# A change to a kernel

A Trainium2 kernel in Tile for eight cores. Each change is traced through the code before it is run; then its result is given, and at the end why.

## The inputs

From the reference program:

~~~python
D_MODEL = 1024
BATCH = 1
SEQ = 1024
DEPTH = 2
N_MIXERS = 2
N_LAYERS_A = (DEPTH + N_MIXERS - 1) // N_MIXERS
N_LAYERS_B = DEPTH // N_MIXERS
LRU_WIDTH = D_MODEL
LRU_HEADS = 4
LRU_HEAD_DIM = LRU_WIDTH // LRU_HEADS
CONV_WIDTH = 4
LRU_C = 8.0
MIN_RAD = 0.9
MAX_RAD = 0.999
POOL_WINDOWS = (2, 4, 8, 16)
POOL_GROUPS = len(POOL_WINDOWS)
POOL_GROUP_DIM = D_MODEL // POOL_GROUPS
D_FF = 4 * D_MODEL
N_MOD = 6
EPS = 1e-6
kernel_name = "hybrid_rglru_multiscale_pool_adaln"
_drawn_inputs = setup_float32
def setup_float32(seed: int = 0) -> dict:
    key = jax.random.key(0)
    ks = jax.random.split(key, 26)
    f32 = jnp.float32
    nrm = lambda k, shape, s: (jax.random.normal(k, shape, f32) * s)
    d, w, hd, na, nb = D_MODEL, LRU_WIDTH, LRU_HEAD_DIM, N_LAYERS_A, N_LAYERS_B
    rad = jnp.sqrt(jax.random.uniform(ks[15], (na, w), f32, MIN_RAD ** 2, MAX_RAD ** 2))
    return {
        "x": nrm(ks[0], (BATCH, SEQ, d), 1.0),
        "c": nrm(ks[1], (BATCH, d), 1.0),
        "w_mod": nrm(ks[2], (DEPTH, d, N_MOD * d), 0.5 * d ** -0.5),
        "b_mod": nrm(ks[3], (DEPTH, N_MOD * d), 0.02),
        "norm_mix_g": 1.0 + nrm(ks[4], (DEPTH, d), 0.05),
        "norm_ffn_g": 1.0 + nrm(ks[5], (DEPTH, d), 0.05),
        "lru_w_y": nrm(ks[6], (na, d, w), d ** -0.5),
        "lru_b_y": nrm(ks[7], (na, w), 0.02),
        "lru_w_in": nrm(ks[8], (na, d, w), d ** -0.5),
        "lru_b_in": nrm(ks[9], (na, w), 0.02),
        "lru_conv_w": nrm(ks[10], (na, CONV_WIDTH, w), CONV_WIDTH ** -0.5),
        "lru_conv_b": nrm(ks[11], (na, w), 0.02),
        "lru_w_a": nrm(ks[12], (na, LRU_HEADS, hd, hd), hd ** -0.5),
        "lru_b_a": nrm(ks[13], (na, LRU_HEADS, hd), 0.02),
        "lru_w_x": nrm(ks[14], (na, LRU_HEADS, hd, hd), hd ** -0.5),
        "lru_b_x": nrm(ks[16], (na, LRU_HEADS, hd), 0.02),
        "lru_lambda": jnp.log(rad) - jnp.log1p(-rad),
        "lru_w_out": nrm(ks[17], (na, w, d), w ** -0.5),
        "lru_b_out": nrm(ks[18], (na, d), 0.02),
        "pool_w": nrm(ks[19], (nb, POOL_GROUPS, POOL_GROUP_DIM, POOL_GROUP_DIM), POOL_GROUP_DIM ** -0.5),
        "pool_scale": 1.0 + nrm(ks[20], (nb, d), 0.1),
        "ffn_w1": nrm(ks[21], (DEPTH, d, D_FF), d ** -0.5),
        "ffn_w2": nrm(ks[22], (DEPTH, D_FF, d), D_FF ** -0.5),
        "final_norm_g": 1.0 + nrm(ks[23], (d,), 0.05),
    }
def setup_float32(seed=0):
    import zlib
    import numpy as np
    out = dict(_drawn_inputs(seed))
    spreads = {}
    factors = {'norm_mix_g': 3.223,
     'lru_b_y': 8.0,
     'lru_b_in': 5.359,
     'lru_conv_b': 5.288,
     'lru_b_a': 8.0,
     'lru_b_x': 8.0,
     'lru_b_out': 8.0,
     'norm_ffn_g': 3.31,
     'pool_scale': 3.232}
    for name, (base, spread) in spreads.items():
        noise = np.random.default_rng([zlib.crc32(name.encode()), seed]).standard_normal(out[name].shape)
        drawn = base * np.exp(spread * noise) if base else spread * noise
        out[name] = __import__('jax').numpy.asarray(drawn.astype(out[name].dtype))
    for name, factor in factors.items():
        out[name] = (out[name] * factor).astype(out[name].dtype)
    return out
def setup_inputs():
    return {k: jnp.asarray(v).astype(jnp.bfloat16) for k, v in setup_float32(0).items()}
~~~

## The kernel

This version passes the check below. Parts that the changes do not touch are left out, as marked.

~~~python
import numpy as np
import ml_dtypes
from concourse import mybir
import concourse.bass as bass
from concourse.libnrt import get_dma_mask_from_physical, logical_to_physical_core_id, PhysicalAddress
F32 = mybir.dt.float32
BF = mybir.dt.bfloat16
ALU = mybir.AluOpType
ACT = mybir.ActivationFunctionType
EPS = 1e-6
WINS = (2, 4, 8, 16)
def input_shard_spec():
    h = "hbm"
    return {
        "lru_w_y": (None, None, h), "lru_w_in": (None, None, h),
        "lru_b_y": (None, h), "lru_b_in": (None, h),
        "lru_conv_w": (None, None, h), "lru_conv_b": (None, h),
        "lru_w_a": (None, h, None, None), "lru_w_x": (None, h, None, None),
        "lru_b_a": (None, h, None), "lru_b_x": (None, h, None),
        "lru_lambda": (None, h), "lru_w_out": (None, h, None),
        "ffn_w1": (None, None, h), "ffn_w2": (None, h, None),
    }
# ... lines 23 to 48 left out
def kernel(tc, ins, outs):
    nc = tc.nc
    out = outs[0]
    POOL = mybir.EngineType.Pool
    EO = {POOL, mybir.EngineType.PE, mybir.EngineType.Activation, mybir.EngineType.DVE}
# ... lines 54 to 61 left out
    with es:
# ... lines 63 to 68 left out
        V, S, G, PE = nc.vector, nc.scalar, nc.gpsimd, nc.tensor
        def mm(name="mm"):
            return pp.tile([128, 512], F32, name=name, tag="mm")
        def sm(name="sm"):
            return ps.tile([128, 512], F32, name=name, tag="sm")
        def T(shape, dt, name, tag=None):
            return cp.tile(shape, dt, name=name, tag=tag or name)
        SYNC = mybir.DependencyInfo(mybir.DependencyClass.Sync, mybir.DependencyReason.DATA)
        issued = []
        pace = [4]
        def load(dst, src):
            i = nc.sync.dma_start(out=dst, in_=src)
            if len(issued) >= pace[0]:
                tc.add_manual_dep(i.ins, issued[-pace[0]], SYNC, reason="load pacing")
            issued.append(i.ins.name)
            return i
        def load_split(dst, src, n):
            k = dst.shape[1] // n
            for i in range(n):
                load(dst[:, i * k:(i + 1) * k], src[:, i * k:(i + 1) * k])
# ... lines 89 to 97 left out
        dum = T([128, 1], F32, "dum")
        V.memset(dum[:], 1.0)
        ones = T([128, 128], BF, "ones")
        V.memset(ones[:], 1.0)
        def table(func):
            S.activation(dum[:], dum[:], func)
        lamr = T([4, 128], BF, "lamr")
        S.dma_start(out=lamr[:], in_=ins["lru_lambda"].rearrange("l (t p) -> (l t) p", p=128))
        crow = T([8, 128], BF, "crow")
        nc.sync.dma_start(out=crow[:], in_=ins["c"][0, :].rearrange("(t p) -> t p", p=128))
        wm1 = T([128, 8, 256], BF, "wm1")
        wmv = ins["w_mod"].rearrange("l (k p) e -> l p k e", p=128)
        for i in range(2):
            load(wm1[:, 4 * i:4 * i + 4, :], wmv[0, :, 4 * i:4 * i + 4, bass.ds(pid * 256, 256)])
        gmr = T([16, 128], BF, "gmr")
        nc.sync.dma_start(out=gmr[:], in_=ins["norm_mix_g"].rearrange("l (t p) -> (l t) p", p=128))
        xtt = T([128, 2, 1024], BF, "xtt")
        xt = [xtt[:, i] for i in range(2)]
# ... lines 116 to 122 left out
        cst = T([128, 32], F32, "cst")
        nc.sync.dma_start(out=cst[:], in_=cst_d[bass.ds(pid, 1), :, :].rearrange("r p c -> (r p) c"))
        prmA = T([24, 128], BF, "prmA")
        prmB = T([44, 128], BF, "prmB")
        def rows_load(tile, srcs):
            a = 0
            for n, src in srcs:
                G.dma_start(out=tile[a:a + n, :], in_=src)
                a += n
# ... lines 132 to 138 left out
        def load_w1(l, hfs=(0, 1)):
            if hfs[0] == 0:
                w1[l] = wp.tile([128, 8, 2048], BF, name=f"w1_{l}", tag="wff")
            v = ins["ffn_w1"][l].rearrange("(k p) f -> p k f", p=128)
            for hf in hfs:
                for i in range(8):
                    load(w1[l][:, i, hf * 1024:(hf + 1) * 1024], v[:, i, hf * 1024:(hf + 1) * 1024])
        def load_w2(l, lo, hi):
            if lo == 0:
                w2[l] = wp.tile([128, 16, 1024], BF, name=f"w2_{l}", tag="wff")
            v = ins["ffn_w2"][l].rearrange("(k p) f -> p k f", p=128)
            for i in range(lo, hi):
                load(w2[l][:, i:i + 1], v[:, i:i + 1])
        idb = T([128, 128], BF, "idb")
        V.tensor_copy(idb[:], idf[:])
        wps0 = [None]
        def warm(n):
            w_ = sm("warm")
            for i in range(n):
                PE.matmul(w_[:, 0:128], lhsT=ones[:], rhs=ones[:], start=True, stop=True)
        with tc.collective(replica_groups=[list(range(8))],
# ... lines 160 to 219 left out
            wmm = wp.tile([128, 8, 1280], BF, name="wmm", tag="wff")
# ... lines 221 to 248 left out
            def halo_tr():
                for d in range(8):
                    PE.transpose(hxb[:, d, :], xh[:, d * 128:(d + 1) * 128], idb[0:4, 0:4])
            def halo_st():
                for d in range(8):
                    PE.matmul(hsp[:, 0:4], lhsT=ones[:], rhs=hsq[:, d, :], start=d == 0, stop=d == 7)
# ... lines 255 to 260 left out
            def rt_tr(i):
                for d in range(8):
                    rtb = rts[d // 4][:].bitcast(BF).rearrange("p (a c) -> p a c", a=4)
                    PE.transpose(rtb[:, d % 4, i * 128:(i + 1) * 128], xt[i][:, d * 128:(d + 1) * 128], idb[:])
            rt_tr(0)
            halo_tr()
            S.copy(hxs[:], hxb)
            S.activation(hsq[:], hxb, ACT.Square)
            rt_tr(1)
            halo_st()
# ... lines 271 to 285 left out
            def ht_tr(i):
                for d in (0, 4, 1, 5, 2, 6, 3, 7):
                    PE.transpose(htb[d // 4][:, d % 4, i * 128:(i + 1) * 128], xn[i][:, d * 128:(d + 1) * 128], idb[:])
# ... lines 289 to 293 left out
            V.tensor_copy(gm[:], gmp[:].bitcast(BF)[:, 0:16])
            hxn = T([128, 8, 4], F32, "hxn")
            V.tensor_tensor(hxn[:], hxs[:], hst[:].unsqueeze(1).broadcast_to([128, 8, 4]), ALU.mult)
            dg = T([128, 16, 128], BF, "dg")
            def diag(q):
                V.tensor_scalar(dg[:, q, :], idb[:], PA[:, 4 + q:5 + q], None, ALU.mult)
            warm(14)
            mt1 = T([128, 16], F32, "mt1")
            V.tensor_copy(mt1[:].rearrange("p (r a) -> p r a", a=2), mtp[:, 0:16].rearrange("p (a r) -> p r a", a=2))
            A0 = T([128, 8], F32, "A0")
            V.scalar_tensor_tensor(out=A0[:], in0=mt1[:, 8:16], scalar=1.0, in1=gm[:, 0:8], op0=ALU.add, op1=ALU.mult)
            hT = T([128, 8, 260], BF, "hT")
            hx = T([128, 8, 4], F32, "hx")
# ... lines 307 to 314 left out
            PA = T([128, 24], F32, "PA")
# ... lines 316 to 318 left out
            for q in (0, 4, 8, 12, 1, 5, 9, 13):
                diag(q)
            xr = T([128, 4, 260], BF, "xr")
            for fp in range(2):
                xp = [mm("xin") for _ in range(2)]
                for ki, k in enumerate((0, 4, 1, 5, 2, 6, 3, 7)):
                    for a in range(2):
                        f = 2 * fp + a
                        PE.matmul(xp[a][:, 0:260], lhsT=win[:, k, f * 128:(f + 1) * 128], rhs=hT[:, k, :], start=ki == 0, stop=ki == 7)
                f = 2 * fp
                S.activation(xr[:, f, :], xp[0][:, 0:260], ACT.Identity, bias=PA[:, f:f + 1])
                V.tensor_scalar(xr[:, f + 1, :], xp[1][:, 0:260], PA[:, f + 1:f + 2], None, ALU.add)
                V.tensor_scalar(xr[:, f:f + 2, 0:4], xr[:, f:f + 2, 0:4], cst[:, 24:25], None, ALU.mult)
                if fp == 0:
                    ppb = sm("ppb")
                    PE.transpose(ppb[:].bitcast(BF)[:, 0:44], prmB[:], idb[0:44, 0:44])
                    PB = T([128, 44], F32, "PB")
                    V.tensor_copy(PB[:], ppb[:].bitcast(BF)[:, 0:44])
                    bah = T([128, 8], F32, "bah")
                    V.tensor_scalar(bah[:], PB[:, 0:8], 0.5, None, ALU.mult)
                    kps = sm("kps")
                    PE.transpose(kps[:, 0:4], ll[:], idf[0:4, 0:4])
                    k2 = T([128, 4], F32, "k2")
                    V.tensor_scalar(k2[:], kps[:, 0:4], 4.0, None, ALU.mult)
                    for q in (2, 6, 10, 14, 3, 7, 11, 15):
                        diag(q)
            ygp = []
            def wy_mm(f):
                p_ = mm("yg")
                for k in range(8):
                    PE.matmul(p_[:, 0:256], lhsT=wy[:, k, f * 128:(f + 1) * 128], rhs=hT[:, k, 4:260], start=k == 0, stop=k == 7)
                ygp.append(p_)
            xc = T([128, 4, 256], BF, "xc")
            def conv(f):
                p_ = mm("cv") if f < 2 else sm("cv2")
                for k in range(4):
                    PE.matmul(p_[:, 0:256], lhsT=dg[:, k * 4 + f, :], rhs=xr[:, f, 1 + k:257 + k], start=k == 0, stop=k == 3)
                V.tensor_scalar(xc[:, f, :], p_[:, 0:256], PA[:, 20 + f:21 + f], None, ALU.add)
# ... lines 357 to 359 left out
            av = thr
            tl = T([128, 4, 256], F32, "tl")
            uu = thi
            snd = T([128, 8], F32, "snd")
            def gate(f):
                hh, jt = f // 2, f % 2
                p_ = mm("gate")
                for g, w in enumerate((wa, wx)):
                    for it in range(2):
                        PE.matmul(p_[:, g * 256:g * 256 + 256], lhsT=w[:, 2 * hh + it, jt * 128:(jt + 1) * 128],
                                  rhs=xc[:, 2 * hh + it, :], start=it == 0, stop=it == 1)
                S.activation(thr[:, f, :], p_[:, 0:256], ACT.Tanh, bias=bah[:, f:f + 1], scale=0.5, accum_out=thsum[:, f:f + 1])
                S.activation(thi[:, f, :], p_[:, 256:512], ACT.Tanh, bias=bah[:, 4 + f:5 + f], scale=0.5)
            def gate_v(f):
                V.tensor_scalar(thr[:, f, :], thr[:, f, :], 1.0, k2[:, f:f + 1], ALU.add, ALU.mult)
                V.scalar_tensor_tensor(out=uu[:, f, :], in0=thi[:, f, :], scalar=1.0, in1=xc[:, f, :], op0=ALU.add, op1=ALU.mult)
            def head(hh):
                hs_ = slice(2 * hh, 2 * hh + 2)
                S.activation(tl[:, hs_, :], thr[:, hs_, :], ACT.Tanh, scale=-0.5)
                S.activation(av[:, hs_, :], thr[:, hs_, :], ACT.Exp)
            def head_u(hh):
                hs_ = slice(2 * hh, 2 * hh + 2)
                V.scalar_tensor_tensor(out=uu[:, hs_, :], in0=av[:, hs_, :], scalar=1.0, in1=uu[:, hs_, :], op0=ALU.add, op1=ALU.mult)
            for f in range(3):
                conv(f)
            gate(0)
            conv(3)
            gate_v(0)
            gate(1)
            gate_v(1)
            gate(2)
            gate_v(2)
            head(0)
            gate(3)
            gate_v(3)
            head(1)
# ... lines 396 to 401 left out
            P_ = T([128, 4, 256], BF, "P_", tag="xn1")
            def prods(f):
                V.tensor_tensor_scan(P_[:, f, :], av[:, f, :], zcol[:].broadcast_to([128, 256]), 1.0, ALU.mult, ALU.add)
# ... lines 405 to 408 left out
            def mod_mm(q0, n):
                mp = sm("mp")
                for q in range(n):
                    for k in range(8):
                        PE.matmul(mp[:, q:q + 1], lhsT=wmm[:, k, (q0 + q) * 128:(q0 + q + 1) * 128], rhs=condT[:, k:k + 1], start=k == 0, stop=k == 7)
                return mp
            def mod_rows(q0, n, bias, rows, sem, mp):
                if q0 == 0:
                    ms = T([128, n], F32, f"ms{q0}")
                    V.tensor_copy(ms[:], mp[:, 0:n])
                    prods(1)
                else:
                    ms = mp
                mt = sm("mt")
# ... lines 423 to 427 left out
            for hh in range(2):
                S.activation(tl[:, 2 * hh:2 * hh + 2, :], tl[:, 2 * hh:2 * hh + 2, :], ACT.Sqrt)
            mod_rows(0, 4, bm2, rows2, sems[2], mod_mm(0, 4))
            warm(46)
            G.tensor_tensor(uu[:, 1, :], uu[:, 1, :], tl[:, 1, :], ALU.mult)
            G.tensor_tensor(uu[:, 3, :], uu[:, 3, :], tl[:, 3, :], ALU.mult)
            V.tensor_tensor(uu[:, 0, :], uu[:, 0, :], tl[:, 0, :], ALU.mult)
            G.tensor_tensor(uu[:, 2, :], uu[:, 2, :], tl[:, 2, :], ALU.mult)
            for f in (0, 1, 3, 2):
                V.tensor_tensor_scan(tl[:, f, :], av[:, f, :], uu[:, f, :], 0.0, ALU.mult, ALU.add)
            V.tensor_copy(snd[:, 4:8].unsqueeze(2), tl[:, :, 255:256])
            pt = sm("pt")
            PE.transpose(pt[0:8, 0:128], snd[:], idf[:])
            prow = T([8, 128], F32, "prow")
            gl = T([128, 4, 256], BF, "gl", tag="gl")
            for f in range(4):
                S.activation(gl[:, f, :], ygp[f][:, 0:256], ACT.Gelu_apprx_tanh, bias=PB[:, 8 + f:9 + f])
            V.tensor_copy(prow[:], pt[0:8, 0:128])
            V.tensor_tensor(tl[:, 0, :], tl[:, 0, :], gl[:, 0, :], ALU.mult)
            inc = cc.remote_dma_broadcast_einops(pfx[:], prow[:], remote_sem=sems[1], repeat="R q p -> S (R q) p")
            cc.wait_inc(sems[1], inc, acquire=[pfx[:]])
            prods(2)
            prods(3)
            for f in range(4):
                G.tensor_tensor(P_[:, f, :], P_[:, f, :], gl[:, f, :], ALU.mult)
                if f == 0:
                    G.tensor_tensor(tl[:, 1, :], tl[:, 1, :], gl[:, 1, :], ALU.mult)
            table(ACT.Sqrt)
            qr_f = T([128, 8, 256], BF, "qr_f", tag="xtt")
            qr_l = T([128, 2, 1024], BF, "qr_l", tag="wm1")
            zh = T([16, 1024], BF, "zh")
            ev = T([128, 8, 1024], BF, "ev", tag="ev")
            mp2 = sm("mp2")
            PE.transpose(mp2[:, 0:32], rows2[:], idf[0:32, 0:32])
            warm(20)
            mt2 = T([128, 32], F32, "mt2")
            V.tensor_copy(mt2[:], mp2[:, 0:32])
# ... lines 465 to 467 left out
            def ffn_mod(l, sc, sh):
                V.scalar_tensor_tensor(out=Af[l][:], in0=sc, scalar=1.0, in1=PB[:, 12 + 8 * l:20 + 8 * l], op0=ALU.add, op1=ALU.mult)
                V.tensor_copy(shb[l][:], sh)
            ffn_mod(0, scf0, shf0)
            gbo = T([128, 8], F32, "gbo")
            V.scalar_tensor_tensor(out=gbo[:], in0=gtm0, scalar=0.5, in1=PB[:, 28:36], op0=ALU.mult, op1=ALU.mult)
            gth = T([128, 8], F32, "gth")
            V.tensor_scalar(gth[:], gtm0, 0.5, None, ALU.mult)
            for f in range(2, 4):
                V.tensor_tensor(tl[:, f, :], tl[:, f, :], gl[:, f, :], ALU.mult)
            for i in range(4):
                G.memset(ev[:, 2 * i:2 * i + 2, :].bitcast(F32), 0.0)
            G.memset(qr_l[:].bitcast(F32), 0.0)
            pb = sm("pb")
            PE.transpose(pb[:, 0:64], pfx[:], idf[0:64, 0:64])
            warm(16)
            pbv = pb[:, 0:64].rearrange("p (r q) -> p q r", q=8)
            Am = T([128, 4, 8], F32, "Am")
            Em = T([128, 4, 8], F32, "Em")
            def cb(a, b):
                return cst[:, a:b].unsqueeze(1).broadcast_to([128, 4, 8])
# ... lines 489 to 492 left out
            V.tensor_tensor_scan(hin[:].rearrange("p q r -> p (q r)"), Am[:].rearrange("p q r -> p (q r)"),
                                 Em[:].rearrange("p q r -> p (q r)"), 0.0, ALU.mult, ALU.add)
            yv = T([128, 4, 256], BF, "yv", tag="xn0")
            def yvf(f):
                V.scalar_tensor_tensor(out=yv[:, f, :], in0=P_[:, f, :], scalar=hin[:, f, 7:8], in1=tl[:, f, :], op0=ALU.mult, op1=ALU.add)
            for f in range(4):
                yvf(f)
            loc = [sems[7]]
            def sibling(arm, dst, src, sem):
                peer = int(arm) ^ 1
                pa = PhysicalAddress.from_phys(peer)
                mask = get_dma_mask_from_physical(int(arm), peer)
                cc.remote_dma(dst, src, remote_sem=sem, local_sem=loc[0], pid=pa.pnc, routing_id=pa.rid, dma_engine_mask=mask)
            def pair_send(dst, src, sem):
                for arm in tc.SwitchCoreId([POOL], n=128):
                    sibling(arm, dst, src, sem)
                cc.wait_inc(sem, 16, acquire=[dst])
# ... lines 510 to 514 left out
            def wop(d):
                o = (d % 4) // 2 * 256
                return wps[2 * (d // 4) + d % 2][:, o:o + 256]
            for fs_, ds_ in (((0,), range(8)), ((1,), range(8)), *(((2, 3), (d,)) for d in range(8))):
              for d in ds_:
                for f in fs_:
                    PE.matmul(wop(d), lhsT=wout[:, f, d * 128:(d + 1) * 128],
                              rhs=yv[:, f, :], start=(f == 0 and d % 4 < 2), stop=f == 3, skip_group_check=True)
            x1 = T([128, 8, 256], F32, "x1")
            def qmd(d):
                src = wop(d)
                if d % 2 == 0:
                    return S.activation(qm[:, d, :], src, ACT.Identity, scale=gth[:, d:d + 1], bias=gbo[:, d:d + 1])
                else:
                    return V.tensor_scalar(qm[:, d, :], src, gth[:, d:d + 1], gbo[:, d:d + 1], ALU.mult, ALU.add)
            for i in range(4):
                qmd(2 * i)
                qlast = qmd(2 * i + 1)
# ... lines 533 to 538 left out
            S.copy(mp1[:], mp1p[:, 0:6])
            warm(16)
            V.tensor_copy(xA[:, :, 256:257], shb[0][:].unsqueeze(2))
            def norm_x(d, l):
                S.activation(xA[:, d, 0:256], x1[:, d, :], ACT.Copy, scale=Af[l][:, d:d + 1])
            def norm_sq(d, c=0):
                if d < 4:
                    G.tensor_tensor(sqb[:, d, c:256], x1[:, d, c:256], x1[:, d, c:256], ALU.mult)
                elif d < 6:
                    V.tensor_tensor(sqb[:, d, c:256], x1[:, d, c:256], x1[:, d, c:256], ALU.mult)
                else:
                    S.activation(sqb[:, d, c:256], x1[:, d, c:256], ACT.Square)
            us = T([128, 16, 256], BF, "us", tag="wout")
            cv = [T([128, 16], F32, f"cv{l}") for l in range(2)]
            mses = [None]
            def ffn_up(l, extra=None):
                s_ = rot.tile([128, 256], F32, name="s_", tag="s_", bufs=1)
                NG = 5
                grp = [mm("up") for _ in range(NG)]
                stp = sm("stp")
                def stat(k):
                    PE.matmul(stp[:, 0:256], lhsT=ones[:], rhs=sqb[:, k, :], start=k == 0, stop=k == 1)
                V.tensor_tensor(sqb[:, 0:2, :], sqb[:, 0:2, :], sqb[:, 2:4, :], ALU.add)
                V.tensor_tensor(sqb[:, 4:6, :], sqb[:, 4:6, :], sqb[:, 6:8, :], ALU.add)
                V.tensor_tensor(sqb[:, 0:2, :], sqb[:, 0:2, :], sqb[:, 4:6, :], ALU.add)
                pend = []
                def second():
                    while pend:
                        f, t_ = pend.pop()
                        if f % 2:
                            S.activation(t_[:], t_[:], ACT.Relu)
                            S.activation(us[:, f, :], t_[:], ACT.Square)
                        else:
                            V.scalar_tensor_tensor(out=us[:, f, :], in0=t_[:], scalar=0.0, in1=t_[:], op0=ALU.max, op1=ALU.mult)
                def evac(f, p_):
                    S.copy(cv[l][:, f:f + 1], p_[:, 256:257])
                    t_ = rot.tile([128, 256], BF, name="t_", tag="t_", bufs=3)
                    V.scalar_tensor_tensor(out=t_[:], in0=s_[:], scalar=cv[l][:, f:f + 1], in1=p_[:, 0:256], op0=ALU.mult, op1=ALU.add)
                    second()
                    pend.append((f, t_))
                for k in range(8):
                    for f in range(NG):
                        PE.matmul(grp[f][:, 0:257], lhsT=w1[l][:, k, f * 128:(f + 1) * 128], rhs=xA[:, k, 0:257], start=k == 0, stop=k == 7)
                    if k == 7:
                        stat(0)
                        stat(1)
                mse = rot.tile([128, 256], F32, name="mse", tag="mse", bufs=1)
                mses[0] = mse
                V.tensor_scalar(mse[:], stp[:, 0:256], 1.0 / 1024, EPS, ALU.mult, ALU.add)
                S.activation(s_[:], mse[:], ACT.Sqrt)
                for f in range(NG):
                    evac(f, grp[f])
                for f in range(NG, 16):
                    p_ = mm("up2")
                    for k in range(8):
                        PE.matmul(p_[:, 0:257], lhsT=w1[l][:, k, f * 128:(f + 1) * 128], rhs=xA[:, k, 0:257], start=k == 0, stop=k == 7)
                    evac(f, p_)
                    if extra is not None:
                        extra(f)
                second()
                return mse
        gbc = T([128, 1024], BF, "gbc", tag="xh")
        bandG = T([128, 4, 256], BF, "bandG", tag="xn1")
        bandA = T([128, 4, 256], BF, "bandA", tag="xn2")
        bfx = T([128, 4, 32], BF, "bfx")
        wpl = T([128, 8, 256], BF, "wpl")
        issued.append(qlast.ins.name)
        pace[0] = 1
        load_w2(0, 0, 1)
        pace[0] = 4
        load_w2(0, 1, 16)
        with tc.collective(replica_groups=[list(range(8))], shared_outs=[rows3[:], qr_f[:], qr_l[:], zh[:], ev[:]], sems=24) as cc1:
            cc = cc1
# ... lines 612 to 617 left out
                V.tensor_tensor(x1[:, d, :], x1[:, d, :], qr_m[d // 2][:, d % 2, :], ALU.add)
                norm_x(d, 0)
            load(gbc[:], ins["final_norm_g"][:].partition_broadcast(128))
            load(bandG[:], band_d[:, :, :])
            load(bfx[:], first_d[bass.ds(pid, 1), :, :, :].rearrange("r p g c -> (r p) g c"))
            load(wpl[:], ins["pool_w"][0].rearrange("g (i p) j -> p (g i) j", p=128))
            load_w1(1)
            for d in range(8):
                norm_sq(d)
            mt3 = T([128, 48], F32, "mt3")
            shm1, scm1, gtm1, shf1, scf1, gtf1 = (mt3[:, 8 * i:8 * i + 8] for i in range(6))
            A1 = T([128, 8], F32, "A1")
            gs1 = T([128, 8], F32, "gs1")
# ... lines 631 to 633 left out
            def layer1_mod(f):
# ... lines 635 to 643 left out
                V.tensor_tensor(g_lo[:], rows3[:], g_hi[:], ALU.subtract)
                V.scalar_tensor_tensor(out=A1[:], in0=scm1, scalar=1.0, in1=gm[:, 8:16], op0=ALU.add, op1=ALU.mult)
                V.tensor_tensor(gs1[:], gtm1, PB[:, 36:44], ALU.mult)
                G.tensor_copy(bandA[:], bandG[:])
                G.tensor_copy(bandA[:, :, 0:16], bfx[:, :, 0:16])
            mse = ffn_up(0, layer1_mod)
            load_w2(1, 0, 10)
            r2 = rot.tile([128, 256], F32, name="r2", tag="jk", bufs=1)
            V.reciprocal(r2[:], mse[:])
            qf = T([128, 8, 256], BF, "qf", tag="hT")
            xb2 = T([128, 8, 256], BF, "xb2", tag="dg")
            x2 = x1
            def arrive(ds):
                for d in ds:
                    V.tensor_tensor(xb2[:, d, :], x1[:, d, :], qr_f[:, d, :], ALU.add)
                    S.activation(sqb[:, d, :], xb2[:, d, :], ACT.Square)
            def arrive2(ds):
                for d in ds:
                    V.tensor_tensor(x2[:, d, :], x1[:, d, :], qr_f[:, d, :], ALU.add)
            pieces = ((0, 1), (2, 3), (4, 5), (6,), (7,))
            for i, ds in enumerate(pieces):
                p_ = mm("dn")
                for a, d in enumerate(ds):
                    for f in range(16):
                        PE.matmul(p_[:, a * 256:a * 256 + 256], lhsT=w2[0][:, f, d * 128:(d + 1) * 128],
                                  rhs=us[:, f, :], start=f == 0, stop=f == 15)
                sl = slice(ds[0], ds[-1] + 1)
                for a, d in enumerate(ds):
                    V.scalar_tensor_tensor(out=qf[:, d, :], in0=p_[:, a * 256:a * 256 + 256], scalar=gtf0[:, d:d + 1], in1=r2[:], op0=ALU.mult, op1=ALU.mult)
                pair_send(qr_f[:, sl, :], qf[:, sl, :], sf[i])
                for d in ds:
                    (V if i > 2 else G).tensor_tensor(x1[:, d, :], x1[:, d, :], qf[:, d, :], ALU.add)
                if i < 2:
                    for d in range(4 * i, 4 * i + 4):
                        S.activation(wpA[:, d, :], wpl[:, d, :], ACT.Copy, scale=A1[:, d:d + 1])
                if i:
                    if i < 4:
# ... lines 681 to 687 left out
            def zmm(g):
                for tt in range(2):
                    for i in range(2):
                        PE.matmul(zps[tt][g // 2][:, (g % 2) * 256:(g % 2) * 256 + 256], lhsT=xb2[:, 2 * g + i, tt * 128:(tt + 1) * 128],
                                  rhs=wpA[:, 2 * g + i, :], start=i == 0, stop=i == 1)
            zs = [T([128, 1024], BF, f"zs{tt}", tag=("xr", "xc")[tt]) for tt in range(2)]
            zmm(0)
            zmm(1)
            S.copy(zs[0][:, 0:512], zps[0][0][:])
            V.tensor_copy(zs[1][:, 0:512], zps[1][0][:])
            zmm(2)
            def sstm(ds):
                for d in ds:
                    for tt in range(2):
                        PE.matmul(sst[:, tt:tt + 1], lhsT=sqb[:, d, tt * 128:(tt + 1) * 128], rhs=ones[:, 0:1],
                                  start=d == 0 and tt == 0, stop=d == 7, skip_group_check=True)
            sstm(range(6))
            arrive((6,))
            S.copy(zs[0][:, 512:768], zps[0][1][:, 0:256])
            gtb = T([128, 1024], F32, "gtb", tag="tl")
            for half in range(2):
                gp = mm("gp")
                for t in range(4):
                    R = 40 + 4 * half + t
# ... lines 712 to 714 left out
            arrive((7,))
            V.tensor_copy(zs[1][:, 512:768], zps[1][1][:, 0:256])
            for d in range(4, 8):
                G.tensor_tensor(x2[:, d, :], x1[:, d, :], qr_f[:, d, :], ALU.add)
            sstm((6, 7))
            zmm(3)
            rst = T([128, 2], F32, "rst")
            V.tensor_scalar(rst[:], sst[:, 0:2], 1.0 / 1024, EPS, ALU.mult, ALU.add)
            S.activation(rst[:], rst[:], ACT.Sqrt)
            V.reciprocal(rst[:], rst[:])
            V.tensor_scalar(bandA[:], bandA[:], rst[:, 0:1], None, ALU.mult)
            V.tensor_scalar(bandG[:, :, 0:128], bandG[:, :, 0:128], rst[:, 1:2], None, ALU.mult)
            for tt in range(2):
                S.copy(zs[tt][:, 768:1024], zps[tt][1][:, 256:512])
            zhs = T([128, 1024], BF, "zhs", tag="gl")
            V.tensor_scalar(zhs[96:128, :], zs[1][96:128, :], rst[96:128, 1:2], None, ALU.mult)
            for half in range(2):
                S.copy(gtb[:, half * 512:(half + 1) * 512], gps[half][:])
            for arm in tc.SwitchCoreId([POOL], n=128):
                r = arm.logical % 8
                tgt = logical_to_physical_core_id(arm.logical - r + (r + 2) % 8, arm.node_id_4)
                pa = PhysicalAddress.from_phys(tgt)
                zmask = get_dma_mask_from_physical(int(arm), tgt)
                cc.remote_dma(zh[:], zhs[112:128, :], remote_sem=sz, local_sem=lz, pid=pa.pnc, routing_id=pa.rid, dma_engine_mask=zmask)
                cc.wait_inc(lz, bin(zmask).count("1"), acquire_for_writing=[zhs[112:128, :]])
                src = logical_to_physical_core_id(arm.logical - r + (r + 6) % 8, arm.node_id_4)
                cc.wait_inc(sz, bin(get_dma_mask_from_physical(src, int(arm))).count("1"), acquire=[zh[:]])
            x3 = x1
            pos = []
            for jp in range(4):
                p_ = mm("po")
                pos.append(p_)
                for tt in (0, 1):
                    for a in range(2):
                        jt = 2 * jp + a
                        js = slice(jt * 128, (jt + 1) * 128)
                        if tt:
                            PE.matmul(p_[:, a * 256 + 128:a * 256 + 256], lhsT=zs[1][:, js], rhs=bandG[:, jp, 0:128], start=False, stop=True, skip_group_check=True)
                        else:
                            PE.matmul(p_[:, a * 256:a * 256 + 256], lhsT=zs[0][:, js], rhs=bandA[:, jp, :], start=a == 0, stop=False, skip_group_check=True)
            V.tensor_copy(xA[:, :, 256:257], shb[1][:].unsqueeze(2))
            hp = sm("hp")
            for jt in range(8):
                PE.matmul(hp[:, jt * 16:jt * 16 + 16], lhsT=zh[:, jt * 128:(jt + 1) * 128], rhs=bfx[0:16, jt // 2, 16:32], start=True, stop=True, skip_group_check=True)
            warm(14)
            hq = T([128, 8, 16], F32, "hq")
            def edge(ds, v):
                return v[:, ds].unsqueeze(2).broadcast_to([128, 4, 16])
            for d in range(8):
                xi = V.scalar_tensor_tensor(out=x3[:, d, :], in0=pos[d // 2][:, (d % 2) * 256:(d % 2) * 256 + 256], scalar=gs1[:, d:d + 1], in1=x2[:, d, :], op0=ALU.mult, op1=ALU.add)
                if d == 5:
                    issued.append(xi.ins.name)
                S.activation(xA[:, d, 16:256], x3[:, d, 16:256], ACT.Copy, scale=Af[1][:, d:d + 1])
                if d % 4 == 3:
                    ds = slice(d - 3, d + 1)
                    if d == 3:
                        V.tensor_tensor(hq[:], hp[:, 0:128].rearrange("p (d c) -> p d c", c=16), gs1[:].unsqueeze(2).broadcast_to([128, 8, 16]), ALU.mult)
                    V.tensor_tensor(x3[:, ds, 0:16], x3[:, ds, 0:16], hq[:, ds], ALU.add)
                    V.tensor_tensor(xA[:, ds, 0:16], x3[:, ds, 0:16], edge(ds, Af[1]), ALU.mult)
                    if d == 3:
                        G.tensor_tensor(sqb[:, ds, 0:16], x3[:, ds, 0:16], x3[:, ds, 0:16], ALU.mult)
                        for e in range(4):
                            norm_sq(e, 16)
                    else:
                        V.tensor_tensor(sqb[:, ds, 0:16], x3[:, ds, 0:16], x3[:, ds, 0:16], ALU.mult)
            for d in range(4, 8):
                norm_sq(d, 16)
            pace[0] = 1
            load_w2(1, 10, 11)
            pace[0] = 4
            load_w2(1, 11, 16)
            x3b = T([128, 8, 256], BF, "x3b", tag="hT")
            xtm = T([128, 2, 1024], BF, "xtm", tag="wax")
            rt1 = T([128, 2], F32, "rt1")
            def token_major(f):
                if f == 5:
                    st = sm("st")
                    for tt in range(2):
                        PE.transpose(st[:, tt:tt + 1], mses[0][0:1, tt * 128:(tt + 1) * 128], idf[0:1, 0:1])
                    V.reciprocal(rt1[:], st[:, 0:2])
                    for d in range(8):
                        S.activation(x3b[:, d, :], x3[:, d, :], ACT.Copy)
                if f in (9, 10):
                    tt = f - 9
                    tp = sm("tp")
                    tpb = tp[:].bitcast(BF)
                    for d in range(8):
                        PE.transpose(tpb[:, d * 128:(d + 1) * 128], x3b[:, d, tt * 128:(tt + 1) * 128], idb[:])
                    S.copy(xtm[:, tt, :], tpb[:])
            ffn_up(1, token_major)
            q1 = T([128, 2, 1024], BF, "q1", tag="hT")
            x4 = [T([128, 1024], F32, "x4a", tag="xTb"), T([128, 1024], F32, "x4b", tag="dg")]
            fo = T([128, 2, 1024], BF, "fo", tag="xtt")
            fs = T([128, 2, 4], F32, "fs")
            fr = T([128, 2], F32, "fr")
            ov = out[0].rearrange("(r p) d -> p r d", p=128)
            V.memset(fs[:], 0.0)
            loc[0] = lq
            parts = ((0, 0, 512), (0, 512, 512), (1, 0, 512), (1, 512, 256), (1, 768, 256))
            def down(i):
                tt, c0, n = parts[i]
                sl = slice(c0, c0 + n)
                p_ = mm("dn1")
                for f in range(16):
                    PE.matmul(p_[:, 0:n], lhsT=us[:, f, tt * 128:(tt + 1) * 128], rhs=w2[1][:, f, sl], start=f == 0, stop=f == 15)
                V.scalar_tensor_tensor(out=q1[:, tt, sl], in0=p_[:, 0:n], scalar=rt1[:, tt:tt + 1], in1=gtb[:, sl], op0=ALU.mult, op1=ALU.mult)
                for arm in tc.SwitchCoreId([POOL], n=128):
                    pr = slice(64, 128) if arm.logical % 2 == 0 else slice(0, 64)
                    sibling(arm, qr_l[pr, tt, sl], q1[pr, tt, sl], sl_[i])
                cc.wait_inc(sl_[i], 16, acquire=[qr_l[:, tt, sl]])
            def own(i):
                tt, c0, n = parts[i]
                sl = slice(c0, c0 + n)
                V.tensor_tensor(x4[tt][:, sl], xtm[:, tt, sl], q1[:, tt, sl], ALU.add)
            def recv(i):
                tt, c0, n = parts[i]
                for e in range(c0, c0 + n, 256):
                    esl = slice(e, e + 256)
                    V.tensor_tensor(x4[tt][:, esl], x4[tt][:, esl], qr_l[:, tt, esl], ALU.add)
                    jk = T([128, 256], BF, "jkk", tag="cs")
                    if i == 4:
                        V.scalar_tensor_tensor(out=jk[:], in0=x4[tt][:, esl], scalar=1.0, in1=x4[tt][:, esl], op0=ALU.mult, op1=ALU.mult, accum_out=fs[:, tt, e // 256:e // 256 + 1])
                    else:
                        S.activation(jk[:], x4[tt][:, esl], ACT.Square, accum_out=fs[:, tt, e // 256:e // 256 + 1])
            def premul(tt, half):
                hsl = slice(half * 512, half * 512 + 512)
                G.tensor_tensor(x4[tt][:, hsl], x4[tt][:, hsl], gbc[:, hsl], ALU.mult)
            def rstd(tt):
                V.reduce_sum(fr[:, tt:tt + 1], fs[:, tt, :], axis=mybir.AxisListType.X)
                S.activation(fr[:, tt:tt + 1], fr[:, tt:tt + 1], ACT.Sqrt, scale=1.0 / 1024, bias=epst[:])
                V.reciprocal(fr[:, tt:tt + 1], fr[:, tt:tt + 1])
            def scaled(tt, half):
                hsl = slice(half * 512, half * 512 + 512)
                S.activation(fo[:, tt, hsl], x4[tt][:, hsl], ACT.Copy, scale=fr[:, tt:tt + 1])
            def gather(tt):
                for arm in tc.SwitchCoreId([POOL], n=128):
                    r = arm.logical % 8
                    phys = [logical_to_physical_core_id(arm.logical - r + q, arm.node_id_4) for q in range(8)]
                    pa = PhysicalAddress.from_phys(phys[0])
                    j, h = r // 2, r % 2
                    pr = slice(64 * h, 64 * h + 64)
                    if r:
                        mask = get_dma_mask_from_physical(int(arm), phys[0])
                        cc.remote_dma(ev[pr, 2 * j + tt, :], fo[pr, tt, :], remote_sem=sg[4 * tt + j], local_sem=lg, pid=pa.pnc, routing_id=pa.rid, dma_engine_mask=mask)
                        if tt:
                            cc.wait_inc(lg, 2 * bin(mask).count("1"), acquire_for_writing=[fo[pr, :, :]])
                    else:
                        for q in range(4):
                            n = sum(bin(get_dma_mask_from_physical(phys[2 * q + e], int(arm))).count("1") for e in range(2) if 2 * q + e)
                            cc.wait_inc(sg[4 * tt + q], n, acquire=[ev[:, 2 * q + tt, :]])
                with tc.If(pid == 0):
                    nc.sync.dma_start(out=ov[0:64, tt, :], in_=fo[0:64, tt, :])
                    nc.sync.dma_start(out=ov[64:128, tt, :], in_=ev[64:128, tt, :])
                    for q in range(1, 4):
                        nc.sync.dma_start(out=ov[:, 2 * q + tt, :], in_=ev[:, 2 * q + tt, :])
            down(0)
            own(0)
            down(1)
            recv(0)
            premul(0, 0)
            own(1)
            down(2)
            recv(1)
            premul(0, 1)
            own(2)
            rstd(0)
            scaled(0, 0)
            scaled(0, 1)
            down(3)
            own(3)
            down(4)
            cc.wait_inc(lq, 16 * len(parts), acquire_for_writing=[q1[:]])
            gather(0)
            recv(2)
            premul(1, 0)
            own(4)
            recv(3)
            recv(4)
            rstd(1)
            scaled(1, 0)
            V.scalar_tensor_tensor(out=fo[:, 1, 512:1024], in0=x4[1][:, 512:1024], scalar=fr[:, 1:2], in1=gbc[:, 512:1024], op0=ALU.mult, op1=ALU.mult)
            gather(1)
~~~

## The check

Each version is built for the chip and then run in the instruction-level simulator with its race detector on. The run must end, and the outputs must be finite and agree with the reference within bounds. A version can fail by a data race, a semaphore race, a deadlock, NaN or inf, wrong values, a read of memory that it has not written, or a refusal by the build. The simulator fills memory that was never written with NaN and refuses most reads of bytes that still belong to an earlier tile. Tile gives a tile its slot at its first write; tiles of one tag take their slots in the order in which the code first writes them, while other ready work may be reordered; a deadlock over slots is found when the kernel is built.

## Change 1, to the kernel above

~~~diff
--- before.py
+++ after.py
@@ -101,10 +101,10 @@
         V.memset(ones[:], 1.0)
         def table(func):
             S.activation(dum[:], dum[:], func)
+        crow = T([8, 128], BF, "crow")
+        S.dma_start(out=crow[:], in_=ins["c"][0, :].rearrange("(t p) -> t p", p=128))
         lamr = T([4, 128], BF, "lamr")
         S.dma_start(out=lamr[:], in_=ins["lru_lambda"].rearrange("l (t p) -> (l t) p", p=128))
-        crow = T([8, 128], BF, "crow")
-        nc.sync.dma_start(out=crow[:], in_=ins["c"][0, :].rearrange("(t p) -> t p", p=128))
         wm1 = T([128, 8, 256], BF, "wm1")
         wmv = ins["w_mod"].rearrange("l (k p) e -> l p k e", p=128)
         for i in range(2):
@@ -297,7 +297,7 @@
             dg = T([128, 16, 128], BF, "dg")
             def diag(q):
                 V.tensor_scalar(dg[:, q, :], idb[:], PA[:, 4 + q:5 + q], None, ALU.mult)
-            warm(14)
+            warm(8)
             mt1 = T([128, 16], F32, "mt1")
             V.tensor_copy(mt1[:].rearrange("p (r a) -> p r a", a=2), mtp[:, 0:16].rearrange("p (a r) -> p r a", a=2))
             A0 = T([128, 8], F32, "A0")
@@ -326,6 +326,9 @@
                         f = 2 * fp + a
                         PE.matmul(xp[a][:, 0:260], lhsT=win[:, k, f * 128:(f + 1) * 128], rhs=hT[:, k, :], start=ki == 0, stop=ki == 7)
                 f = 2 * fp
+                if fp == 0:
+                    for q in (2, 6, 10, 14, 3, 7, 11, 15):
+                        diag(q)
                 S.activation(xr[:, f, :], xp[0][:, 0:260], ACT.Identity, bias=PA[:, f:f + 1])
                 V.tensor_scalar(xr[:, f + 1, :], xp[1][:, 0:260], PA[:, f + 1:f + 2], None, ALU.add)
                 V.tensor_scalar(xr[:, f:f + 2, 0:4], xr[:, f:f + 2, 0:4], cst[:, 24:25], None, ALU.mult)
@@ -340,8 +343,6 @@
                     PE.transpose(kps[:, 0:4], ll[:], idf[0:4, 0:4])
                     k2 = T([128, 4], F32, "k2")
                     V.tensor_scalar(k2[:], kps[:, 0:4], 4.0, None, ALU.mult)
-                    for q in (2, 6, 10, 14, 3, 7, 11, 15):
-                        diag(q)
             ygp = []
             def wy_mm(f):
                 p_ = mm("yg")
@@ -383,9 +384,9 @@
             for f in range(3):
                 conv(f)
             gate(0)
-            conv(3)
             gate_v(0)
             gate(1)
+            conv(3)
             gate_v(1)
             gate(2)
             gate_v(2)
@@ -473,8 +474,7 @@
             V.scalar_tensor_tensor(out=gbo[:], in0=gtm0, scalar=0.5, in1=PB[:, 28:36], op0=ALU.mult, op1=ALU.mult)
             gth = T([128, 8], F32, "gth")
             V.tensor_scalar(gth[:], gtm0, 0.5, None, ALU.mult)
-            for f in range(2, 4):
-                V.tensor_tensor(tl[:, f, :], tl[:, f, :], gl[:, f, :], ALU.mult)
+            V.tensor_tensor(tl[:, 2, :], tl[:, 2, :], gl[:, 2, :], ALU.mult)
             for i in range(4):
                 G.memset(ev[:, 2 * i:2 * i + 2, :].bitcast(F32), 0.0)
             G.memset(qr_l[:].bitcast(F32), 0.0)
@@ -496,6 +496,8 @@
             def yvf(f):
                 V.scalar_tensor_tensor(out=yv[:, f, :], in0=P_[:, f, :], scalar=hin[:, f, 7:8], in1=tl[:, f, :], op0=ALU.mult, op1=ALU.add)
             for f in range(4):
+                if f == 2:
+                    V.tensor_tensor(tl[:, 3, :], tl[:, 3, :], gl[:, 3, :], ALU.mult)
                 yvf(f)
             loc = [sems[7]]
             def sibling(arm, dst, src, sem):
@@ -523,7 +525,7 @@
             x1 = T([128, 8, 256], F32, "x1")
             def qmd(d):
                 src = wop(d)
-                if d % 2 == 0:
+                if d % 2 == 0 or d == 7:
                     return S.activation(qm[:, d, :], src, ACT.Identity, scale=gth[:, d:d + 1], bias=gbo[:, d:d + 1])
                 else:
                     return V.tensor_scalar(qm[:, d, :], src, gth[:, d:d + 1], gbo[:, d:d + 1], ALU.mult, ALU.add)
@@ -579,7 +581,7 @@
                 for k in range(8):
                     for f in range(NG):
                         PE.matmul(grp[f][:, 0:257], lhsT=w1[l][:, k, f * 128:(f + 1) * 128], rhs=xA[:, k, 0:257], start=k == 0, stop=k == 7)
-                    if k == 7:
+                    if k == 6:
                         stat(0)
                         stat(1)
                 mse = rot.tile([128, 256], F32, name="mse", tag="mse", bufs=1)
@@ -621,6 +623,7 @@
             load(bandG[:], band_d[:, :, :])
             load(bfx[:], first_d[bass.ds(pid, 1), :, :, :].rearrange("r p g c -> (r p) g c"))
             load(wpl[:], ins["pool_w"][0].rearrange("g (i p) j -> p (g i) j", p=128))
+            pace[0] = 3
             load_w1(1)
             for d in range(8):
                 norm_sq(d)
@@ -647,7 +650,6 @@
                 G.tensor_copy(bandA[:], bandG[:])
                 G.tensor_copy(bandA[:, :, 0:16], bfx[:, :, 0:16])
             mse = ffn_up(0, layer1_mod)
-            load_w2(1, 0, 10)
             r2 = rot.tile([128, 256], F32, name="r2", tag="jk", bufs=1)
             V.reciprocal(r2[:], mse[:])
             qf = T([128, 8, 256], BF, "qf", tag="hT")
@@ -723,11 +725,11 @@
             S.activation(rst[:], rst[:], ACT.Sqrt)
             V.reciprocal(rst[:], rst[:])
             V.tensor_scalar(bandA[:], bandA[:], rst[:, 0:1], None, ALU.mult)
+            zhs = T([128, 1024], BF, "zhs", tag="gl")
+            V.tensor_scalar(zhs[96:128, :], zs[1][96:128, :], rst[96:128, 1:2], None, ALU.mult)
             V.tensor_scalar(bandG[:, :, 0:128], bandG[:, :, 0:128], rst[:, 1:2], None, ALU.mult)
             for tt in range(2):
                 S.copy(zs[tt][:, 768:1024], zps[tt][1][:, 256:512])
-            zhs = T([128, 1024], BF, "zhs", tag="gl")
-            V.tensor_scalar(zhs[96:128, :], zs[1][96:128, :], rst[96:128, 1:2], None, ALU.mult)
             for half in range(2):
                 S.copy(gtb[:, half * 512:(half + 1) * 512], gps[half][:])
             for arm in tc.SwitchCoreId([POOL], n=128):
@@ -780,10 +782,12 @@
             for d in range(4, 8):
                 norm_sq(d, 16)
             pace[0] = 1
-            load_w2(1, 10, 11)
+            load_w2(1, 0, 1)
             pace[0] = 4
-            load_w2(1, 11, 16)
+            load_w2(1, 1, 16)
             x3b = T([128, 8, 256], BF, "x3b", tag="hT")
+            for d in range(8):
+                S.activation(x3b[:, d, :], x3[:, d, :], ACT.Copy)
             xtm = T([128, 2, 1024], BF, "xtm", tag="wax")
             rt1 = T([128, 2], F32, "rt1")
             def token_major(f):
@@ -792,8 +796,6 @@
                     for tt in range(2):
                         PE.transpose(st[:, tt:tt + 1], mses[0][0:1, tt * 128:(tt + 1) * 128], idf[0:1, 0:1])
                     V.reciprocal(rt1[:], st[:, 0:2])
-                    for d in range(8):
-                        S.activation(x3b[:, d, :], x3[:, d, :], ACT.Copy)
                 if f in (9, 10):
                     tt = f - 9
                     tp = sm("tp")
@@ -810,7 +812,7 @@
             ov = out[0].rearrange("(r p) d -> p r d", p=128)
             V.memset(fs[:], 0.0)
             loc[0] = lq
-            parts = ((0, 0, 512), (0, 512, 512), (1, 0, 512), (1, 512, 256), (1, 768, 256))
+            parts = ((0, 0, 512), (0, 512, 512), (1, 0, 512), (1, 512, 384), (1, 896, 128))
             def down(i):
                 tt, c0, n = parts[i]
                 sl = slice(c0, c0 + n)
@@ -828,14 +830,13 @@
                 V.tensor_tensor(x4[tt][:, sl], xtm[:, tt, sl], q1[:, tt, sl], ALU.add)
             def recv(i):
                 tt, c0, n = parts[i]
-                for e in range(c0, c0 + n, 256):
-                    esl = slice(e, e + 256)
-                    V.tensor_tensor(x4[tt][:, esl], x4[tt][:, esl], qr_l[:, tt, esl], ALU.add)
-                    jk = T([128, 256], BF, "jkk", tag="cs")
-                    if i == 4:
-                        V.scalar_tensor_tensor(out=jk[:], in0=x4[tt][:, esl], scalar=1.0, in1=x4[tt][:, esl], op0=ALU.mult, op1=ALU.mult, accum_out=fs[:, tt, e // 256:e // 256 + 1])
-                    else:
-                        S.activation(jk[:], x4[tt][:, esl], ACT.Square, accum_out=fs[:, tt, e // 256:e // 256 + 1])
+                sl = slice(c0, c0 + n)
+                V.tensor_tensor(x4[tt][:, sl], x4[tt][:, sl], qr_l[:, tt, sl], ALU.add)
+                jk = T([128, 512], BF, "jkk", tag="gl")
+                if i == 4:
+                    V.scalar_tensor_tensor(out=jk[:, 0:n], in0=x4[tt][:, sl], scalar=1.0, in1=x4[tt][:, sl], op0=ALU.mult, op1=ALU.mult, accum_out=fs[:, tt, i % 2 * 2 + i // 4:i % 2 * 2 + i // 4 + 1])
+                else:
+                    S.activation(jk[:, 0:n], x4[tt][:, sl], ACT.Square, accum_out=fs[:, tt, i % 2 * 2:i % 2 * 2 + 1])
             def premul(tt, half):
                 hsl = slice(half * 512, half * 512 + 512)
                 G.tensor_tensor(x4[tt][:, hsl], x4[tt][:, hsl], gbc[:, hsl], ALU.mult)
@@ -873,22 +874,22 @@
             recv(0)
             premul(0, 0)
             own(1)
-            down(2)
             recv(1)
             premul(0, 1)
-            own(2)
             rstd(0)
             scaled(0, 0)
             scaled(0, 1)
+            gather(0)
+            down(2)
+            own(2)
             down(3)
             own(3)
+            recv(2)
+            recv(3)
             down(4)
             cc.wait_inc(lq, 16 * len(parts), acquire_for_writing=[q1[:]])
-            gather(0)
-            recv(2)
             premul(1, 0)
             own(4)
-            recv(3)
             recv(4)
             rstd(1)
             scaled(1, 0)
~~~

### Trace

1. Hunks in order:
 - `crow` moves to ScalarE's DMA queue, ahead of `lamr`.
 - `warm(14)` becomes `warm(8)`.
 - Eight `diag` calls (`dg`, `PA`) move ahead of the `xr` evacuation.
 - `conv(3)` moves after `gate(1)`.
 - The `tl[:, 3]` product moves to just before `yvf(2)`.
 - `qmd(7)` goes to ScalarE.
 - `stat` runs at k == 6.
 - `pace[0] = 3` is set before `load_w1(1)`.
 - `load_w2(1, 0, 10)` is removed; all 16 pieces load later (tag "wff").
 - The `zhs` scaling (tag "gl") moves before the bandG scaling and before the copies into `zs[tt][:, 768:1024]`.
 - The `x3b` copies (tag "hT") move before `ffn_up(1)`.
 - `parts` becomes 384/128 at its tail; `recv` uses one `jk` [128,512] in tag "gl" and new `fs` columns.
 - `gather(0)`, `down(2)` and the receives are reordered.

2. `crow` is still written whole, [8,128], from `c` under the same name. `S.dma_start` is already used by `lamr`, so a plain load there is legal. The shorter `warm` only rewrites its scratch PSUM tile.

3. Do the earlier diagonals read an unset `PA`? The calls for q = 0, 4, 8, 12, 1, 5, 9, 13 stand before the fp loop and read the same `PA` tile. The moved ones read columns 4+2=6 up to 4+15=19 of 24. `conv(f)` uses `dg[k*4+f]`: f=0 needs 0,4,8,12, f=2 needs 2,6,10,14, and f=3 needs 3,7,11,15. All sixteen are written before the first conv, and no read is left bare.

4. `conv(3)` writes `xc[:, 3]`. `gate(0)` and `gate(1)` have hh = 0 and read `xc[:, 0]` and `xc[:, 1]`. `gate(2)` has hh = 1 and reads indices 2 and 3, and comes after `conv(3)`. `gate_v(0)` touches f=0 only. The PSUM tile for f=3 is of the "sm" tag, so the order of "mm" tiles is unchanged.

5. Is `tl[:, 3]` multiplied before use? `for f in range(4)` reaches f == 2, multiplies row 3, then runs `yvf(2)` and `yvf(3)`; rows 0 and 1 were multiplied earlier, row 2 in the kept line. Each row gets `gl` exactly once.

6. `qmd(7)` reads `wop(7)`: o = 3//2*256 = 256 in `wps[3]`, while d=5 reads columns 0:256 of that bank on VectorE. The Trainium skill's PSUM page says two engines reading one bank and quadrant together collide. Both reads are of one tile, and Tile serialises two engines on one bank of a tensor, so the pair is ordered. The ScalarE form with pointer scale and bias matches the one used for even d.

7. `stat(0)` and `stat(1)` at k == 6 read `sqb[:, 0:2]`, whose three additions are issued above the loop. `stp` is its own "sm" tile, so its start flag cannot clear bits in the five `grp` banks. `mse` still follows.

8. The loads: `pace[0] = 3` only ties each load to the third one before it. The first `w2[1]` piece is now `load_w2(1, 0, 1)` with pace 1, tied to `issued[-1]`, which is `xi` at d == 5. The calls give pieces 0 and 1..15, sixteen in all. The tag order "wff" remains w1_1 then w2_1, and `w2[1]` is first read in `down(0)`. The earlier readers of that tag do not wait on `xi`'s successors, so no cycle shows.

9. `zhs`: the moved line is `V.tensor_scalar(zhs[96:128, :], zs[1][96:128, :], rst[96:128, 1:2], ...)`. The input covers all 1024 columns on partitions 96..127. Who has written them at that point?
 - columns 0:512: `V.tensor_copy(zs[1][:, 0:512], zps[1][0][:])`, above;
 - columns 512:768: `V.tensor_copy(zs[1][:, 512:768], zps[1][1][:, 0:256])`, after `arrive((7,))`, above;
 - columns 768:1024: only `S.copy(zs[tt][:, 768:1024], zps[tt][1][:, 256:512])` with tt = 1, which now stands below the moved line.

10. Could the scheduler put that copy first? Tile derives dependencies from the traced order. With the read traced first, the later copy is a write after that read and must wait for it. The reordering of ready work cannot reverse this, so every schedule reads 256 columns (512 bytes per partition) before their only writer.

11. What lies in those bytes? `zs[1]` is `T([128, 1024], BF, ..., tag="xc")`, 2048 bytes per partition. The earlier tile of that tag, `xc` [128,4,256] BF, also has 2048 bytes, so columns 768:1024 sit where `xc[:, 3, :]` was. The `zs[1]` tile has never written them, so they hold another tile's data. The printed lines between `zs = [...]` and the moved line contain no other write to `zs[1]`; lines 712 to 714 are left out, inside the loop that fills `gp` for `gtb`. The copy that does write the columns is printed and lies below.

12. Does the value matter? `cc.remote_dma(zh[:], zhs[112:128, :], ...)` sends all columns, and `hp` uses `zh[:, jt*128:...]` for jt 6 and 7, which are columns 768:1024. The read is therefore live; but the refusal of the read comes before any wrong value.

13. Remaining places, briefly.
 - `x3b` copies read `x3` after all edge additions in the d loop, and `q1` in "hT" still follows `x3b`'s transposes.
 - `parts`: 512+384+128 covers 1024 for tt=1.
 - `fs` columns: i=0→0, i=1→2, i=2→0, i=3→2, i=4→0+1=1. They are distinct per tt, and the memset zeroes the others.
 - `jk` is 1024 bytes in the 2048-byte "gl" slot, after `zhs`, whose send is waited on with `lz`.

14. `gather(0)` before `down(2)`: core 0 waits for `sg` from peers. Their `gather(0)` needs only parts 0 and 1 from siblings, which core 0 sends earlier. `lq` is still waited to 16*5 = 80 after `down(4)`, so no circular wait appears.

15. Weighing: one fault is certain on every schedule, the `zhs` read of `zs[1][96:128, 768:1024]` before its writer, in bytes left by `xc`. Every other change closed. The forecast is that the simulator refuses that read, ahead of any wrong halo value.

Verdict before the run: it reads memory that it has not written, or goes out of bounds (chance of passing: 3 in 100).

### Result

The version read memory that it had not written, or went out of bounds.

~~~text
concourse.bass_interp.WorkerFailure: Worker process crashed during simulation: 1 (exit code 1), 2 (exit code 1), 7 (exit code 1), 8 (exit code 1)
Worker 1 raised RuntimeError: Attempt to read data for sbuf tensor zs1_2586 (id: 141) accessed memory that's potentially conflicting with
- xc_478 (line 75, id: 70)
(The other workers' errors are in this exception's `raised`, and on stderr.)
~~~

## Trying a fix

Step 9 found this fault: the message's `zs1` is `zs[1]`, and `xc` is step 11's earlier tile of that tag. A repair can put the `zs[tt][:, 768:1024]` copies before the `zhs` scaling; raising them keeps `zhs` ahead of the `bandG` scaling, as the change intends.

~~~diff
--- before.py
+++ after.py
@@ -726,9 +726,9 @@
             V.reciprocal(rst[:], rst[:])
             V.tensor_scalar(bandA[:], bandA[:], rst[:, 0:1], None, ALU.mult)
+            for tt in range(2):
+                S.copy(zs[tt][:, 768:1024], zps[tt][1][:, 256:512])
             zhs = T([128, 1024], BF, "zhs", tag="gl")
             V.tensor_scalar(zhs[96:128, :], zs[1][96:128, :], rst[96:128, 1:2], None, ALU.mult)
             V.tensor_scalar(bandG[:, :, 0:128], bandG[:, :, 0:128], rst[:, 1:2], None, ALU.mult)
-            for tt in range(2):
-                S.copy(zs[tt][:, 768:1024], zps[tt][1][:, 256:512])
             for half in range(2):
                 S.copy(gtb[:, half * 512:(half + 1) * 512], gps[half][:])
~~~

All 1024 columns of `zs[1]` now have a writer traced before the `zhs` read, and `zmm(3)`, which feeds the last copies, already stands above them. No tile, semaphore count or ScalarE order changes. The remaining risk is a fault that the crash hid, chiefly `jk` taking the slot of the sent `zhs`, or `gather(0)` ahead of `down(2)`; both look ordered by their announced counts, so a pass is likely. Chance of passing: 83 in 100.

The patched version passed the check.

The pass confirms that the full-width read is in order once the copies stand first, and it met neither hidden fault that the forecast feared, though no run tested those hunks alone; the patched version was not run on a chip. The patch cures the fault. It gives up having `zhs` ahead of the copies. Only the tt = 1 copy had to precede; scaling columns 0:768 early and the rest later would also do.

## Why change 1 failed

The rule comes from the traced order and the checker: a later copy must wait for an earlier read and cannot supply it, and the simulator refuses most reads of bytes that still belong to an earlier tile, this one included. In the kernel before the change the last copy stood first, which protected the read.

A chip would be harmed too: it would scale stale values into `zhs` and send them on to `hp`. The code shows this path; no chip run was made.

The trace in hindsight. The forecast was right; steps 9 to 11 decided it and hold. Two steps are false in part. Step 14 says "`gather(0)` needs only parts 0 and 1 from siblings, which core 0 sends earlier"; only core 1 has core 0 as its sibling (`int(arm) ^ 1`), and each other pair exchanges parts 0 and 1 itself. Its finding of no circular wait stands. Step 8's statement that earlier "wff" readers do not wait on successors of `xi` is false for `w1[1]`: `ffn_up(1)` reads it together with `xA`, whose row 5 is made from the `x3` row that `xi` writes. Its finding of no cycle stands, since `w2[1]` is first read in `down(0)`, after `ffn_up(1)`. The pass of the patched version settles the doubts about `w2[1]`, `gather(0)` and the new `parts` in the simulator.

To carry over. When a read of a tile is moved earlier, list the ranges written above its new place; of a tile filled in pieces, a read, unless it is one of the few that the simulator does not refuse, may take only ranges whose writes stand above it, whether the slot is fresh or reused.
